# A change to a kernel

A Trainium2 kernel in raw Bass for eight cores. Each change is traced through the code before it is run; then its result is given, and at the end why.

## The inputs

From the reference program:

~~~python
D_MODEL = 1024
BATCH = 16
SEQ = 2048
DEPTH = 1
CHUNK = 64
MLSTM_HEADS = 4
MLSTM_HEAD_DIM = 256
MLSTM_DIM = MLSTM_HEADS * MLSTM_HEAD_DIM
FOX_HEADS = 16
FOX_HEAD_DIM = 64
FOX_DIM = FOX_HEADS * FOX_HEAD_DIM
Q_BLOCK = 128
FFN_DIM = 2816
CONV_WIDTH = 3
EPS = 1e-6
IN_SPLITS = (MLSTM_DIM, MLSTM_DIM, MLSTM_DIM, MLSTM_DIM, MLSTM_HEADS, MLSTM_HEADS,
             FOX_DIM, FOX_DIM, FOX_DIM, FOX_HEADS, D_MODEL, D_MODEL)
IN_COLS = sum(IN_SPLITS)
def setup_inputs(seed: int = 0) -> dict:
    key = jax.random.key(seed)
    ks = jax.random.split(key, 24)
    def nrm(k, shape, scale):
        return jax.random.normal(k, shape, jnp.float32) * scale
    L = DEPTH
    return {
        "x": nrm(ks[0], (BATCH, SEQ, D_MODEL), 1.0),
        "c": nrm(ks[1], (BATCH, D_MODEL), 1.0),
        "w_ada": nrm(ks[2], (L, D_MODEL, 6 * D_MODEL), 0.02),
        "b_ada": nrm(ks[3], (L, 6 * D_MODEL), 0.01),
        "norm1_w": 1.0 + nrm(ks[4], (L, D_MODEL), 0.02),
        "w_in": nrm(ks[5], (L, D_MODEL, IN_COLS), D_MODEL ** -0.5),
        "b_mlstm_i": nrm(ks[6], (L, MLSTM_HEADS), 0.1),
        "b_mlstm_f": jnp.linspace(3.0, 6.0, MLSTM_HEADS, dtype=jnp.float32) + nrm(ks[7], (L, MLSTM_HEADS), 0.1),
        "mlstm_norm_w": 1.0 + nrm(ks[8], (L, MLSTM_DIM), 0.02),
        "b_fox_f": jnp.linspace(1.0, 5.0, FOX_HEADS, dtype=jnp.float32) + nrm(ks[9], (L, FOX_HEADS), 0.1),
        "fox_q_norm_w": 1.0 + nrm(ks[10], (L, FOX_HEAD_DIM), 0.02),
        "fox_k_norm_w": 1.0 + nrm(ks[11], (L, FOX_HEAD_DIM), 0.02),
        "w_branch_mlstm": nrm(ks[12], (L, MLSTM_DIM, D_MODEL), MLSTM_DIM ** -0.5),
        "w_branch_fox": nrm(ks[13], (L, FOX_DIM, D_MODEL), FOX_DIM ** -0.5),
        "w_out": nrm(ks[14], (L, D_MODEL, D_MODEL), D_MODEL ** -0.5),
        "norm2_w": 1.0 + nrm(ks[15], (L, D_MODEL), 0.02),
        "w_up": nrm(ks[16], (L, D_MODEL, 2 * FFN_DIM), D_MODEL ** -0.5),
        "conv_w": nrm(ks[17], (L, CONV_WIDTH, 2 * FFN_DIM), CONV_WIDTH ** -0.5),
        "conv_b": nrm(ks[18], (L, 2 * FFN_DIM), 0.01),
        "w_down": nrm(ks[19], (L, FFN_DIM, D_MODEL), FFN_DIM ** -0.5),
    }
~~~

## The kernel

This version passes the check below. Parts that the changes do not touch are left out, as marked.

~~~python
import contextlib
import itertools
import numpy as np
import concourse.bass as bass
import concourse.mybir as mybir
from concourse.bass_utils import run_bass_kernel_spmd
F32 = mybir.dt.float32
BF16 = mybir.dt.bfloat16
AF = mybir.ActivationFunctionType
ALU = mybir.AluOpType
NCORES = 8
S = 2048
NB = 16
D = 1024
KC = 8
FF = 2816
NF = 22
EPS = 1e-6
O_MQ, O_MK, O_MV, O_MO, O_MI, O_MF = 0, 1024, 2048, 3072, 4096, 4100
O_FQ, O_FK, O_FV, O_FF, O_GA, O_GB = 4104, 5128, 6152, 7176, 7192, 8216
H_ = 4
B2, H4, P8, J16 = range(2), range(4), range(8), range(NB)
# ... lines 23 to 36 stand in the diff
QK = [("q", 0), ("q", 1), ("q", 2), ("q", 3), ("k", 0), ("k", 1), ("k", 2), ("k", 3)]
def group_at(N, off):
    p, n = (N - off) // 40 + 1, (N - off) % 40
    if N - off < -40 or p > 7 or n % 10 not in (0, 3):
        return None
    return p, 2 * (n // 10) + (n % 10 == 3)
class Sig:
    def __init__(self, nc, st, name, keys):
        self.h = st.enter_context(nc.semaphore(name))
        self.at = {k: i + 1 for i, k in enumerate(keys)}
        self.step = 1
    def __getitem__(self, k):
        return self.at[k]
class Landed:
    def __init__(self, nc, st, name, per=1):
        self.h = st.enter_context(nc.semaphore(name))
        self.per = per
    def nth(self, n):
        return 16 * self.per * n
def prod(*a):
    return list(itertools.product(*a))
def build_program():
# ... lines 59 to 87 left out
    w_bf_v = w_bf.rearrange("(k p) n -> p k n", p=128)
    w_out_v = w_out.rearrange("(k p) n -> p k n", p=128)
    w_up_v = w_up.rearrange("(k p) n -> p k n", p=128)
    w_down_v = w_down.rearrange("(k p) n -> p k n", p=128)
    with contextlib.ExitStack() as st0:
        def SB(st, name, shape, dt):
            return st.enter_context(nc.sbuf_tensor(name, list(shape), dt))
        bkp = [st0.enter_context(nc.psum_tensor(f"bkp{i}", [128, 1024], F32)) for i in range(4)]
        bk = [bkp[i // 2][:, (i % 2) * 512:(i % 2 + 1) * 512] for i in range(8)]
        def bkb(i):
            return bk[i][:].bitcast(BF16)
        ident_bf = SB(st0, "ident_bf", [128, 128], BF16)
# ... lines 100 to 105 stand in the diff
        cT_sb = SB(st0, "cT_sb", [128, KC, 2], F32)
        sc = SB(st0, "sc", [128, KC, 2], BF16)
        badaT = SB(st0, "badaT", [128, 48], F32)
        n1w = SB(st0, "n1w", [128, KC], F32)
        n2w = SB(st0, "n2w", [128, KC], F32)
        mnw = SB(st0, "mnw", [128, KC], F32)
        bi = SB(st0, "bi", [4, 1], F32)
        nbf20 = SB(st0, "nbf20", [20, 1], F32)
        fqw_s = SB(st0, "fqw_s", [128, 1], F32)
        fkw_s = SB(st0, "fkw_s", [128, 1], F32)
        convw = SB(st0, "convw", [128, 44, 3], F32)
        convb = SB(st0, "convb", [128, 44], F32)
        adaT = SB(st0, "adaT", [128, 48, 2], F32)
        a1 = SB(st0, "a1", [128, KC, 2], F32)
        a2 = SB(st0, "a2", [128, KC, 2], F32)
        grow = SB(st0, "grow", [2, 2048], F32)
        wi = SB(st0, "wi", [128, KC, 4], BF16)
        wf = SB(st0, "wf", [128, KC, 20], BF16)
        with contextlib.ExitStack() as st:
            wa = [SB(st, f"wa{i}", [128, KC, 512], BF16) for i in range(4)]
        hT = SB(st0, "hT", [128, KC, S], BF16)
# ... lines 127 to 141 left out
        SB(st0, "hold", [128, 6144], BF16)
# ... lines 143 to 147 left out
        with contextlib.ExitStack() as st:
            xs[0] = [SB(st, f"xs0{i}", [128, D], F32) for i in range(3)]
            norm_bufs(st, "a", 0, NB)
            ones = [SB(st, f"ones{i}", [3, S], BF16) for i in range(2)]
# ... lines 152 to 177 left out
            oS = SB(st, "oS", [128, 8, 258], F32)
            hmtm = [SB(st, f"hmtm{i}", [128, 4, 256], BF16) for i in range(2)]
            junk4 = SB(st, "junk4", [128, 256], BF16)
            DTa = SB(st, "DTa", [128, S], F32)
            Eba = SB(st, "Eba", [128, S], F32)
            ktm = [SB(st, "ktm0", [128, NB, 256], BF16), ktm1]
            vA = [SB(st, "vA0", [128, NB, 258], BF16), vA1]
            STb = [SB(st, "STb0", [128, S], BF16), STb1]
            kT = SB(st, "kT", [128, 2, S], BF16)
            qT = [SB(st, "qT0", [128, 2, S], BF16), qT1]
        Xm = ipre
        hfT = SB(st2, "hfT", [128, KC, S], BF16)
# ... lines 190 to 196 stand in the diff
            with contextlib.ExitStack() as sta_:
# ... lines 198 to 204 stand in the diff
            wo = [SB(st, "wo0", [128, KC, 512], BF16)]
        with contextlib.ExitStack() as st:
            wo.append(SB(st, "wo1", [128, KC, 512], BF16))
            sg = [SB(st, f"sg{i}", [128, 512], F32) for i in range(2)]
        with contextlib.ExitStack() as st5:
            mgT = SB(st5, "mgT", [128, KC, S], BF16)
            wot = SB(st5, "wot", [128, KC, D], BF16)
            with contextlib.ExitStack() as st:
                w5 = {nm: [SB(st, f"w5{nm}0", [128, KC, 256], BF16)] for nm in W5}
                for nm in W5:
                    w5[nm].append(SB(st, f"w5{nm}1", [128, KC, 256], BF16))
            with contextlib.ExitStack() as st:
# ... lines 217 to 231 left out
            g2bc = SB(st, "g2bc", [128, D], F32)
            gT = SB(st, "gT", [128, NF, 1024], BF16)
            cg = [SB(st, f"cg{i}", [128, 1024], F32) for i in range(2)]
            hal = SB(st, "hal", [128, 44, 2], F32)
            hc = SB(st, "hc", [128, 44, 2], F32)
            hx = SB(st, "hx", [128, 44], F32)
            xq = [SB(st, f"xq{i}", [128, D], F32) for i in range(2)]
            ot = [SB(st, f"ot{i}", [128, D], F32) for i in range(2)]
        SS, MD, M2, VAR, FAC = range(5)
        w5src = {"bm": (w_bm_v, 0), "bf": (w_bf_v, 0), "ga": (w_in_v, O_GA), "gb": (w_in_v, O_GB)}
        def sig(name, keys):
            return Sig(nc, st0, name, keys)
# ... lines 244 to 250 stand in the diff
        l_ar = [landed(f"l_ar{i}") for i in range(4)]
        s_sc = sig("s_sc", ["sc"])
        s_ada = sig("s_ada", ["first"] + [*range(8)])
        s_adaT = sig("s_adaT", ["s0", "s1", "a0", "a1", "g0", "g1", "g2", "g3", "r0", "r1"])
        l_xs = {b: [landed(f"l_xs{b}{i}") for i in range(3)] for b in B2}
        l_xr = [landed(f"l_xr{i}") for i in range(2)]
        l_st1 = [landed(f"l_st1{i}") for i in range(3)]
        nkeys = [(b, t, j) for b in B2 for t in NG for j in J16]
        s_nsq = sig("s_nsq", nkeys)
        s_nln = sig("s_nln", nkeys)
        s_nst = sig("s_nst", nkeys)
# ... lines 262 to 265 left out
        s_pr2 = sig("s_pr2", prod(B2, J16))
        s_x1m = sig("s_x1m", prod(B2, J16))
        s_x1 = sig("s_x1", prod(B2, J16))
        s_gb = sig("s_gb", prod(B2, range(2), range(2)))
        s_gbc = sig("s_gbc", prod(B2, range(2), range(2)))
# ... lines 271 to 273 left out
        s_gmm = sig("s_gmm", prod(B2, range(4), "if"))
        s_gev = sig("s_gev", prod(B2, range(4), "if"))
        s_spl = sig("s_spl", B2)
        s_gd = sig("s_gd", [(b, n) for b in B2 for n in ("F", "A", "G0", "G", "X", "At", "Xt", "GB", "TW", "TD", "n0", "d0", "n1", "d1", "n2")])
        s_gtp = sig("s_gtp", prod(B2, "AXG"))
        l_mw = {n: landed(f"l_m{n}") for n in "qkv"}
        s_one = sig("s_one", B2)
        s_stA = sig("s_stA", prod(B2, "WDE"))
        ht4 = prod(B2, H4, range(4))
# ... lines 283 to 286 left out
        s_mpj = sig("s_mpj", prod(B2, H4, range(24)))
        s_mev = sig("s_mev", prod(B2, H4, range(24)))
# ... lines 289 to 293 left out
        s_upd = sig("s_upd", prod(B2, H4, range(NB - 1), range(2)))
        s_C = sig("s_C", prod(B2, H4, range(1, NB), range(2)))
        s_Cb = sig("s_Cb", prod(B2, H4, range(1, NB)))
        s_o = sig("s_o", prod(B2, H4, J16))
        s_oS = sig("s_oS", prod(B2, H4, J16))
        s_ss = sig("s_ss", prod(B2, H4, J16))
        s_den = sig("s_den", prod(B2, H4, range(4), ("m1", "md", "m2", "var")))
        s_var = sig("s_var", prod(B2, H4, range(4), ("ln", "fac")))
        s_hm = sig("s_hm", ht4)
        s_ht = sig("s_ht", ht4)
        s_hte = sig("s_hte", ht4)
# ... lines 305 to 311 stand in the diff
        s_fraw = sig("s_fraw", fqk)
        s_fss = sig("s_fss", fqk)
        s_fln = sig("s_fln", fqk)
        s_frs = sig("s_frs", fqk)
        s_fst = sig("s_fst", fqk)
        s_fv = sig("s_fv", prod(B2, P8, range(4)))
        att = prod(B2, range(320))
# ... lines 319 to 325 stand in the diff
        l_wo = [landed(f"l_wo{i}") for i in range(2)]
        s_og = sig("s_og", ct)
        s_sg = sig("s_sg", ct)
        s_hg = sig("s_hg", ct)
        l_w5 = {n: [landed(f"l_w5{n}{i}") for i in range(2)] for n in ("bm", "bf", "ga", "gb")}
        l_wot = landed("l_wot", 2)
        s_br = sig("s_br", [(*k, n) for k in ct for n in ("bm", "bf", "ga", "gb")])
        s_bs = sig("s_bs", [(*k, n) for k in ct for n in ("ga", "gb")])
        s_bt = sig("s_bt", [(*k, n) for k in ct for n in ("t1", "t2", "mg")])
        l_wug = [landed(f"l_wug{i}") for i in range(2)]
        l_wuv = [landed(f"l_wuv{i}") for i in range(2)]
        l_wdn = landed("l_wdn", 6)
        ft = prod(B2, range(2), range(NF))
# ... lines 339 to 344 left out
        s_hc = sig("s_hc", prod(B2, ("w1", "x", "w", "c0")))
        s_dn = sig("s_dn", prod(B2, J16))
        s_om = sig("s_om", prod(B2, J16))
        s_ot = sig("s_ot", prod(B2, J16))
# ... lines 349 to 355 left out
        def pe_program(e):
# ... lines 357 to 363 left out
            def transposes(b, t, j):
# ... lines 365 to 367 left out
                for hf, cs in ((0, range(NA[t])), (1, range(NA[t], KC))):
# ... lines 369 to 371 left out
                    for i, c in enumerate(cs):
                        m = e.transpose(out=bkb(tb[hf])[:, i * 128:(i + 1) * 128], in_=xb[:, c * 128:(c + 1) * 128], identity=ident_bf[:])
                    m.then_inc(s_tp.h, 1)
            def gate_rows(b, g):
                for hf in range(2):
                    group(bk[6 + hf][:], [(sel[0:2, b * 128:(b + 1) * 128], grow[0:2, g * 1024 + hf * 512:g * 1024 + (hf + 1) * 512])], s_gb.h)
            def gates(b):
                e.wait_ge(l_wi.h, l_wi.nth(b + 1))
                e.wait_ge(l_wf.h, l_wf.nth(b + 1))
# ... lines 381 to 386 left out
            def gate_columns(b):
                e.wait_ge(s_gev.h, s_gev[b, 3, "f"])
                e.wait_ge(s_gd.h, s_gd[b, "A"])
                for j in range(NB):
                    m = e.transpose(out=bk[0][:, j * 4:(j + 1) * 4], in_=Am[0:4, j * 128:(j + 1) * 128], identity=ident_f[0:4, 0:4])
                m.then_inc(s_gtp.h, 1)
                e.wait_ge(s_gd.h, s_gd[b, "X"])
                for j in range(NB):
                    m = e.transpose(out=bk[1][:, j * 4:(j + 1) * 4], in_=Xm[0:4, j * 128:(j + 1) * 128], identity=ident_f[0:4, 0:4])
                m.then_inc(s_gtp.h, 1)
                for h in H4:
                    m = group(bk[2][:, h * 17:(h + 1) * 17], [(sel[0:4, h * 128:(h + 1) * 128], Grow[0:4, 0:S + 1:128])])
                m.then_inc(s_gtp.h, 1)
            def prep(b, n):
                sl = n % 2
                def proj(pj, w_, c, t):
                    if pj >= 2:
                        e.wait_ge(s_mev.h, s_mev[b, n, pj - 2])
                    elif n >= 1:
# ... lines 406 to 421 left out
                for t in range(4):
                    if t == 0:
                        e.wait_ge(l_mw["k"].h, l_mw["k"].nth(4 * b + n + 1))
                    yield from proj(2 * t, wk, 0, t)
                    yield from proj(2 * t + 1, wk, 1, t)
                for t in range(4):
                    if t >= 1:
                        e.wait_ge(s_dtE.h, s_dtE[b, n, t - 1])
                    elif n >= 1:
                        e.wait_ge(s_kte.h, s_kte[b, n - 1, 3])
                    group(bk[4], [(sel[0:4, n * 128:(n + 1) * 128], Grow[0:4, 1 + t * 512:1 + (t + 1) * 512])], s_Gb.h)
                    yield
                    if t == 0:
                        e.wait_ge(l_mw["q"].h, l_mw["q"].nth(4 * b + n + 1))
# ... lines 436 to 438 left out
                for t in range(4):
# ... lines 440 to 443 left out
                    for jj in range(4):
                        j = t * 4 + jj
                        for c in range(2):
                            m = e.transpose(out=bkb(4)[:, jj * 256 + c * 128:jj * 256 + (c + 1) * 128], in_=kT[:, c, j * 128:(j + 1) * 128], identity=ident_bf[:])
# ... lines 448 to 458 left out
                    if t == 0:
                        e.wait_ge(l_mw["v"].h, l_mw["v"].nth(4 * b + n + 1))
                    yield from proj_v(16 + 2 * t, 2 * t)
                    yield from proj_v(17 + 2 * t, 2 * t + 1)
            def heads(b, stream):
                def upd(h, j):
# ... lines 465 to 467 left out
                    for c in range(2):
                        if j >= 1:
                            e.wait_ge(s_C.h, s_C[b, h, j, c])
                        elif h >= 1:
                            e.wait_ge(s_C.h, s_C[b, h - 1, NB - 1, c])
                        group(bk[c][:, 0:257], [(ktm[sl][:, j, c * 128:(c + 1) * 128], vA[sl][:, j, 0:257])], s_upd.h)
                def output(h, j):
# ... lines 475 to 480 left out
                    elif h >= 1:
                        e.wait_ge(s_oS.h, s_oS[b, h - 1, 14 + j])
                    ps = bk[2 + j % 2][:, 0:257]
                    if j == 0:
                        group(ps, [(STb[sl][:, js], vA[sl][:, j, 0:257])], s_o.h)
                    else:
                        e.wait_ge(s_qE.h, s_qE[b, h, j // 4])
                        e.wait_ge(s_Cb.h, s_Cb[b, h, j])
                        group(ps, [(STb[sl][:, js], vA[sl][:, j, 0:257])] + [(qT[sl][:, c, js], Cb[j % 2][:, c, 0:257]) for c in range(2)], s_o.h)
                def turn(h, g):
# ... lines 491 to 495 left out
                    elif (h, g) == (0, 0):
                        e.wait_ge(s_STb.h, s_STb[b, 0, 3])
                    for c in range(2):
                        for jj in range(4):
                            m = e.transpose(out=bkb(5)[:, c * 512 + jj * 128:c * 512 + (jj + 1) * 128], in_=hmtm[g % 2][:, jj, c * 128:(c + 1) * 128], identity=ident_bf[:])
# ... lines 501 to 508 left out
                for h in H4:
                    fill, steps = (prep(b, h + 1), [(2, 2)] * NB) if h + 1 < 4 else (stream, LAST)
                    for j in range(NB):
                        if j < NB - 1:
                            upd(h, j)
                        for _ in range(steps[j][0]):
                            next(fill, None)
                        output(h, j)
                        for _ in range(steps[j][1]):
                            next(fill, None)
                        if j == 2 and h >= 1:
                            turn(h - 1, 3)
                        elif j % 4 == 2 and j >= 6:
                            turn(h, j // 4 - 1)
                turn(3, 3)
# ... lines 524 to 559 stand in the diff
                    B, r = n // 10, n % 10
                    sl, nw = p % 2, 4 * b + p // 2 + 1
                    if r < 6:
                        i = 2 * B + (r >= 3)
                        l_, t = QK[i]
                        w_ = (wq2, wk2)[l_ == "k"][sl]
                        ps = bk[6 + (3 * B + (r >= 3)) % 2]
                        if r == 0:
                            e.wait_ge(l_fw[l_][sl].h, l_fw[l_][sl].nth(nw))
                            if B:
                                e.wait_ge(s_fln.h, s_fln[b, p, 2 * B - 1])
                            elif p:
# ... lines 572 to 574 left out
                        elif r == 3:
                            if B:
                                e.wait_ge(s_fv.h, s_fv[b, p, B - 1])
                            elif p:
                                e.wait_ge(s_fv.h, s_fv[b, p - 1, 3])
                            else:
                                e.wait_ge(s_mev.h, s_mev[b, 3, 23])
                        for k in ((0, 1, 2), (3, 4, 5), (6, 7), (0, 1, 2), (3, 4), (5, 6, 7))[r]:
                            m = e.matmul(ps, lhsT=w_[:, k, :], rhs=hT[:, k, t * 512:(t + 1) * 512], start=(k == 0), stop=(k == KC - 1))
                        if k == KC - 1:
                            m.then_inc(s_fpj.h, 1)
                    else:
                        if r == 6:
                            e.wait_ge(l_fw["v"][sl].h, l_fw["v"][sl].nth(nw))
                            e.wait_ge(s_fln.h, s_fln[b, p, 2 * B])
                        jj = r - 6
                        j = B * 4 + jj
                        m = group(bk[6 + (3 * B + 2) % 2][:, jj * 128:(jj + 1) * 128], [(hT[:, k, j * 128:(j + 1) * 128], wv2[sl][:, k, :]) for k in range(KC)])
                        if jj == 3:
                            m.then_inc(s_fpj.h, 1)
                def squares(p, i):
                    e.wait_ge(s_fsq.h, s_fsq[b, p, i])
                    e.wait_ge(s_fraw.h, s_fraw[b, p, i])
                    group(bk[6 + (3 * (i // 2) + i % 2) % 2], [(bdones[:], sq[i % 2][:])], s_fss.h)
                for N in range(-40, 320):
# ... lines 600 to 607 left out
                    if b == 0 and N in ADA_N:
                        i = ADA_N.index(N)
                        e.wait_ge(l_ar[i].h, l_ar[i].nth(1))
                        if i >= 2:
                            e.wait_ge(s_adaT.h, s_adaT[f"g{i - 2}"])
                        else:
                            e.wait_ge(s_fv.h, s_fv[b, 7, 3])
# ... lines 615 to 617 left out
            def o_gate(b):
                for c in range(KC):
                    half, cl = c // 4, (c % 4) * 128
                    if b == 0 and c >= 4:
                        i = c - 4
                        e.wait_ge(l_ar[i].h, l_ar[i].nth(2))
# ... lines 624 to 626 left out
                    if c % 4 == 0:
                        e.wait_ge(l_wo[half].h, l_wo[half].nth(b + 1))
# ... lines 629 to 633 left out
            def branch(b):
                for c in range(KC):
                    c2, cl = c // 2, (c % 2) * 128
                    sl = c2 % 2
                    for t in range(4):
# ... lines 639 to 641 left out
                        for q, (nm, src) in enumerate((("bm", hmT), ("bf", hfT), ("ga", hT), ("gb", hT))):
                            if c % 2 == 0 and t == 0:
                                e.wait_ge(l_w5[nm][sl].h, l_w5[nm][sl].nth(2 * b + c2 // 2 + 1))
                            if n5 >= 2:
                                pc, pt = divmod(n5 - 2, 4)
# ... lines 647 to 651 left out
            def out_proj(b):
# ... lines 653 to 659 left out
                e.wait_ge(l_wot.h, l_wot.nth(b + 1))
# ... lines 661 to 667 left out
            def mlp(b):
                gate_rows(b, 1)
                for half in range(2):
                    for f in range(NF):
                        u_ = half * (NF // 2) + f // 2
                        sl, fl = u_ % 2, (f % 2) * 128
                        if f % 2 == 0:
                            n = b * 11 + u_ // 2 + 1
                            e.wait_ge(l_wug[sl].h, l_wug[sl].nth(n))
                            e.wait_ge(l_wuv[sl].h, l_wuv[sl].nth(n))
                        for q, (n, w_) in enumerate((("g", wug), ("v", wuv))):
# ... lines 679 to 681 left out
                            elif half == 1:
                                e.wait_ge(s_om.h, s_om[b, 4 + pr])
                            elif pr == 3:
# ... lines 685 to 689 left out
                    if half == 0:
                        e.wait_ge(l_wdn.h, l_wdn.nth(b + 1))
# ... lines 692 to 713 left out
            e.wait_ge(s_const.h, s_const["ones"])
            e.wait_ge(s_sc.h, 1)
            for i in range(4):
                e.wait_ge(l_wa[i].h, l_wa[i].nth(1))
# ... lines 718 to 738 left out
        def act_program(e):
            def stats(b, t, j, x_ap):
# ... lines 741 to 747 left out
                e.activation(out=stt[t, b][s2][:, 2:3], in_=stt[t, b][s2][:, 1:2], func=AF.Exp, scale=-0.5).then_inc(s_nst.h, 1)
            def evac(b, t, j, aX, sh0):
                e.wait_ge(s_tp.h, s_tp[b, t, j, 0])
                tb = 4 + j % 2 if t == "a" else 6
                for c in range(NA[t]):
                    m = e.activation(out=hT[:, c, j * 128:(j + 1) * 128], in_=bkb(tb)[:, c * 128:(c + 1) * 128], func=AF.Identity,
                                     bias=adaT[:, sh0 + c, b:b + 1], scale=aX[:, c, b:b + 1])
                m.then_inc(s_evA.h, 1)
            def gates(b):
                for t in range(4):
                    ts_ = slice(t * 512, (t + 1) * 512)
                    e.wait_ge(s_gmm.h, s_gmm[b, t, "i"])
                    e.activation(out=ipre[:, ts_], in_=bk[t % 2][0:4, :], func=AF.Identity, bias=bi[:, 0:1]).then_inc(s_gev.h, 1)
                    e.wait_ge(s_gmm.h, s_gmm[b, t, "f"])
                    e.activation(out=spl[:, ts_], in_=bk[2 + t % 2][0:20, :], func=AF.Exp, bias=nbf20[:, 0:1], scale=-1.0).then_inc(s_gev.h, 1)
                e.wait_ge(s_gev.h, s_gev[b, 3, "f"])
                e.activation(out=spl[:], in_=spl[:], func=AF.Ln, bias=1.0).then_inc(s_spl.h, 1)
            def gate_factors(b):
                e.wait_ge(s_gd.h, s_gd[b, "TW"])
                e.activation(out=WA[:], in_=TW[:], func=AF.Exp).then_inc(s_stA.h, 1)
                e.wait_ge(s_gd.h, s_gd[b, "TD"])
                e.activation(out=DC[:], in_=TD[:], func=AF.Exp).then_inc(s_stA.h, 1)
                e.activation(out=EX[:], in_=X_tm[:].rearrange("p (j h) -> p h j", h=4), func=AF.Exp).then_inc(s_stA.h, 1)
            def prep(b, n):
                sl = n % 2
                def evac(pj, dst, scl):
                    yield
                    e.wait_ge(s_mpj.h, s_mpj[b, n, pj])
                    e.activation(out=dst, in_=bk[6 + pj % 2], func=AF.Identity, scale=scl).then_inc(s_mev.h, 1)
                    yield
                def evac_v(pj, j2):
                    yield
                    e.wait_ge(s_mpj.h, s_mpj[b, n, pj])
                    e.activation(out=vA[sl][:, j2 * 2:j2 * 2 + 2, 0:256], in_=bk[6 + pj % 2].rearrange("p (j c) -> p j c", c=256), func=AF.Identity).then_inc(s_mev.h, 1)
# ... lines 782 to 789 left out
                for t in range(4):
# ... lines 791 to 794 left out
                    for jj in range(4):
                        j = 4 * t + jj
                        m = e.activation(out=DTa[:, j * 128:(j + 1) * 128], in_=bk[4][:, jj * 128:(jj + 1) * 128], func=AF.Exp, bias=A_tm[:, j * 4 + n:j * 4 + n + 1], scale=-1.0)
                    m.then_inc(s_dtD.h, 1)
                    for jj in range(4):
                        j = 4 * t + jj
                        m = e.activation(out=Eba[:, j * 128:(j + 1) * 128], in_=bk[4][:, jj * 128:(jj + 1) * 128], func=AF.Exp, bias=GB[:, n, j:j + 1], scale=-1.0)
# ... lines 802 to 812 left out
            def heads(b, stream):
                def state(h, j):
# ... lines 815 to 817 left out
                    elif h >= 1:
                        e.wait_ge(s_o.h, s_o[b, h - 1, NB - 1])
                    e.activation(out=Cb[j % 2][:, :, 0:257], in_=Cf[j % 2][:], func=AF.Identity).then_inc(s_Cb.h, 1)
# ... lines 821 to 825 left out
                def factor(h, g):
# ... lines 827 to 831 left out
                    e.activation(out=sh[:, FAC, gs], in_=sh[:, VAR, gs], func=AF.Exp, scale=-0.5).then_inc(s_var.h, 1)
                def normed(h, g):
# ... lines 834 to 836 left out
                    elif h >= 1:
                        e.wait_ge(s_ht.h, s_ht[b, h - 1, g + 2])
                    for jj in range(4):
                        j = 4 * g + jj
                        m = e.activation(out=hmtm[g % 2][:, jj, :], in_=oS[:, j % 8, 0:256], func=AF.Identity, scale=sta[h % 2][:, FAC, j:j + 1])
# ... lines 842 to 849 left out
                e.wait_ge(l_np.h, l_np.nth(b + 1))
                for h in H4:
                    fill, steps = (prep(b, h + 1), [(2, 2)] * NB) if h + 1 < 4 else (stream, LAST)
                    for j in range(NB):
                        if j < NB - 1:
                            state(h, j + 1)
                        for _ in range(sum(steps[j])):
                            next(fill, None)
                        square(h, j)
                        if j % 4 == 0 and (h, j) != (0, 0):
                            factor(*((h, j // 4 - 1) if j else (h - 1, 3)))
                        if j % 4 == 1 and (h, j) != (0, 1):
                            normed(*((h, j // 4 - 1) if j > 1 else (h - 1, 3)))
                factor(3, 3)
# ... lines 864 to 874 stand in the diff
                        e.wait_ge(s_fss.h, s_fss[b, p, i] - 2)
                    e.activation(out=sq[i % 2][:], in_=bk[6 + (3 * (i // 2) + i % 2) % 2], func=AF.Square).then_inc(s_fsq.h, 1)
                def root_ln(p, i):
                    e.wait_ge(s_fss.h, s_fss[b, p, i])
                    if p or i >= 2:
                        e.wait_ge(s_fst.h, s_fst[b, p, i] - 2)
                    e.activation(out=rs[i % 2][:], in_=bk[6 + (3 * (i // 2) + i % 2) % 2], func=AF.Ln, bias=EPS, scale=1.0 / 64).then_inc(s_fln.h, 1)
                def root_exp(p, i):
                    e.wait_ge(s_fln.h, s_fln[b, p, i])
                    e.activation(out=rs[i % 2][:], in_=rs[i % 2][:], func=AF.Exp, scale=-0.5).then_inc(s_frs.h, 1)
# ... lines 885 to 890 stand in the diff
                        square(*group_at(N, 3))
# ... lines 892 to 897 stand in the diff
                        n = c * 4 + t
                        e.wait_ge(s_og.h, s_og[b, c, t])
                        if n >= 2:
                            e.wait_ge(s_hg.h, s_hg[b, (n - 2) // 4, (n - 2) % 4])
                        e.activation(out=sg[n % 2][:], in_=bk[n % 4][:], func=AF.Sigmoid).then_inc(s_sg.h, 1)
            def branch(b):
                for c in range(KC):
                    for t in range(4):
                        n5 = c * 4 + t
                        pb0 = (n5 % 2) * 4
                        for q, (nm, dst) in enumerate((("ga", sga), ("gb", sgb))):
# ... lines 909 to 912 left out
            def mlp(b):
                def first_tap(half, f, n, q, cbuf):
# ... lines 915 to 919 left out
                    e.activation(out=cbuf[f % 2][:], in_=bkp[2 * (f % 2) + q][:], func=AF.Identity, bias=convb[:, w_:w_ + 1], scale=convw[:, w_, 2:3]).then_inc(s_c.h, 1)
# ... lines 921 to 930 left out
                if b == 0:
                    for jj in range(9):
                        for j in (2 * jj, 2 * jj + 1):
                            if j < NB:
                                e.wait_ge(l_xs[1][j % 3].h, l_xs[1][j % 3].nth(j // 3 + 1))
# ... lines 936 to 938 left out
            e.wait_ge(l_small.h, l_small.nth(1))
            e.activation(out=sc[:], in_=cT_sb[:], func=AF.Silu).then_inc(s_sc.h, 1)
            for j in range(NB + 8):
                if j < NB:
                    e.wait_ge(l_xs[0][j % 3].h, l_xs[0][j % 3].nth(j // 3 + 1))
# ... lines 944 to 969 left out
        def dve_program(e):
# ... lines 971 to 988 left out
            def gates(b):
# ... lines 990 to 1008 left out
                e.wait_ge(s_gd.h, s_gd[b, "n0"])
# ... lines 1010 to 1042 left out
            def heads(b, stream):
                def carry(h, j):
                    for c in range(2):
                        e.wait_ge(s_upd.h, s_upd[b, h, j, c])
                        if c == 0:
                            if j >= 2:
                                e.wait_ge(s_Cb.h, s_Cb[b, h, j - 1])
                            elif h >= 1:
# ... lines 1051 to 1084 left out
                e.wait_ge(l_np.h, l_np.nth(b + 1))
                for h in H4:
                    fill, steps = (prep(b, h + 1), [(2, 2)] * NB) if h + 1 < 4 else (stream, LAST)
                    for j in range(NB):
                        if j < NB - 1:
                            carry(h, j)
                        for _ in range(steps[j][0]):
                            next(fill, None)
                        out_copy(h, j)
                        for _ in range(steps[j][1]):
                            next(fill, None)
                        if j % 4 == 0 and (h, j) != (0, 0):
                            variance(*((h, j // 4 - 1) if j else (h - 1, 3)))
                        if j == 2 and h >= 1:
                            turned(h - 1, 3)
                        elif j % 4 == 2 and j >= 6:
                            turned(h, j // 4 - 1)
# ... lines 1102 to 1109 stand in the diff
                    if n >= 3:
                        e.wait_ge(s_fst.h, s_fst[b, p, i] - 3)
                    e.tensor_copy(out=raw[n % 3][:], in_=bk[6 + (3 * (i // 2) + i % 2) % 2]).then_inc(s_fraw.h, 1)
                def normed(p, i):
                    l_, t = QK[i]
                    aug, wcol = ((qaug, fqw_s), (kaug, fkw_s))[l_ == "k"]
                    e.wait_ge(s_frs.h, s_frs[b, p, i])
                    e.wait_ge(s_fraw.h, s_fraw[b, p, i])
                    if p >= 2 and i == 0:
                        e.wait_ge(s_fs.h, s_fs[b, 40 * (p - 2) + 39])
                    for hh in range(2):
                        pr = slice(hh * 64, hh * 64 + 64)
                        m = e.scalar_tensor_tensor(out=aug[p % 2][hh][0:64, t * 512:(t + 1) * 512], in0=raw[(8 * p + i) % 3][pr, :], scalar=wcol[pr, 0:1], in1=rs[i % 2][pr, :],
                                                   op0=ALU.mult, op1=ALU.mult)
                    m.then_inc(s_fst.h, 1)
                def value_copy(p, B):
# ... lines 1126 to 1160 stand in the diff
                    if group_at(N, 8):
                        normed(*group_at(N, 8))
                    if n % 10 == 0 and -40 < N <= 280:
                        value_copy((N - 1) // 40 + 1, (N - 1) % 40 // 10)
                    for off in (1, 2, 3):
                        q, m_ = divmod(N - off, 40)
                        if N - off >= 0 and m_ in UNIT_END:
                            if off < 3:
                                reciprocal(q, UNIT_END[m_], off - 1)
                            else:
                                divide(q, UNIT_END[m_])
                    yield
# ... lines 1173 to 1198 left out
            def residual(b, j):
# ... lines 1200 to 1202 left out
                if j >= 3:
                    e.wait_ge(l_st1[s3].h, l_st1[s3].nth((5 + (s3 == 0)) * b + (j - 3) // 3 + 1))
                e.tensor_tensor(out=x1[s3][:], in0=bkp[s3][:], in1=g1bc[:], op=ALU.mult).then_inc(s_x1m.h, 1)
                e.wait_ge(l_xr[sl].h, l_xr[sl].nth(n // 2 + 1))
                e.wait_ge(s_x1m.h, s_x1m[b, j])
                e.tensor_tensor(out=x1[s3][:], in0=x1[s3][:], in1=xr[sl][:], op=ALU.add).then_inc(s_x1.h, 1)
            def mlp(b):
# ... lines 1210 to 1217 left out
                def tap1(half, f, n, q, cbuf):
                    w_, ps, c_ = f + q * NF, bkp[2 * (f % 2) + q], cbuf[f % 2]
                    e.wait_ge(s_c.h, s_c[b, half, f, n])
                    if half == 0:
                        e.tensor_copy(out=hal[:, w_, :], in_=ps[:, 1022:1024])
                    e.scalar_tensor_tensor(out=c_[:, 1:1024], in0=ps[:, 0:1023], scalar=convw[:, w_, 1:2], in1=c_[:, 1:1024],
# ... lines 1224 to 1226 left out
                def tap0(half, f, n, q, cbuf):
                    w_, ps, c_ = f + q * NF, bkp[2 * (f % 2) + q], cbuf[f % 2]
# ... lines 1229 to 1231 left out
                    e.scalar_tensor_tensor(out=c_[:, 2:1024], in0=ps[:, 0:1022], scalar=convw[:, w_, 0:1], in1=c_[:, 2:1024],
                                           op0=ALU.mult, op1=ALU.add).then_inc(s_t0.h, 1)
                for half in range(2):
# ... lines 1235 to 1248 left out
                    for jj in range(8):
# ... lines 1250 to 1255 left out
                        if n >= 2:
                            e.wait_ge(l_so[sl].h, l_so[sl].nth(n // 2))
                        e.tensor_tensor(out=ot[sl][:], in0=bkp[jj % (4 - 2 * half)][:], in1=g2bc[:], op=ALU.mult).then_inc(s_om.h, 1)
                        e.wait_ge(l_xq[sl].h, l_xq[sl].nth(n // 2 + 1))
# ... lines 1260 to 1263 left out
            e.wait_ge(l_small.h, l_small.nth(1))
# ... lines 1265 to 1295 left out
                    if j < NB:
                        residual(b, j)
                    if 1 <= j <= NB:
                        scale_x(b, "b", j - 1, x1[(j - 1) % 3][:])
                    if j >= 2:
                        evac(b, "b", j - 2, a2, 24)
                stage_end(e, stage_no(b, 6))
                mlp(b)
                stage_end(e, stage_no(b, 7))
        def pool_program(e):
            def load(dst, src, sem):
# ... lines 1307 to 1312 stand in the diff
            e.wait_ge(s_const.h, s_const["ident_f"])
            e.tensor_copy(out=ident_bf[:], in_=ident_f[:]).then_inc(s_const.h, 1)
            e.affine_select(out=mask01[:], in_=tmpc[:, 0:128], pattern=[[1, 128]], compare_op=ALU.is_ge, fill=0.0, base=0, channel_multiplier=-1).then_inc(s_const.h, 1)
            e.wait_ge(s_const.h, s_const["mask01"])
            e.tensor_scalar(out=maskb[:], in0=mask01[:], scalar1=-1.0, scalar2=30000.0, op0=ALU.add, op1=ALU.mult).then_inc(s_const.h, 1)
            e.memset(bdones[:], 0.0).then_inc(s_const.h, 1)
            e.wait_ge(s_const.h, s_const["bd0"])
            e.memset(bdones[0:64, 0:64], 1.0).then_inc(s_const.h, 1)
            e.memset(bdones[64:128, 64:128], 1.0).then_inc(s_const.h, 1)
            e.affine_select(out=sel[:].rearrange("p (h j) -> p h j", j=128), in_=tmpc[0:4, :].rearrange("p (h j) -> p h j", j=128),
                            pattern=[[-1, 4], [0, 128]], compare_op=ALU.is_equal, fill=0.0, base=0, channel_multiplier=1).then_inc(s_const.h, 1)
            for i in range(2):
                m = e.memset(ones[i][:], (1.0, -1.0)[i])
            m.then_inc(s_const.h, 1)
            def gate_and_head_weights(b):
                load(wi[:], w_in_v[:, :, O_MI:O_MI + 4], l_wi)
                load(wf[:, :, 0:4], w_in_v[:, :, O_MF:O_MF + 4], l_wf)
                load(wf[:, :, 4:20], w_in_v[:, :, O_FF:O_FF + 16], l_wf)
                for n, t_, o in (("k", wk, O_MK), ("q", wq, O_MQ), ("v", wv, O_MV)):
                    load(t_[:], w_in_v[:, :, o:o + 256], l_mw[n])
            e.wait_ge(s_xn.h, s_xn[0, "a", 9])
            gate_and_head_weights(0)
            stage_end(e, stage_no(0, 1))
            for b in B2:
                for h in H4:
# ... lines 1338 to 1360 left out
                if b == 0:
                    e.wait_ge(s_fst.h, s_fst[b, 7, 7])
                    e.wait_ge(s_fo.h, s_fo[b, 279])
# ... lines 1364 to 1414 left out
        def sp_program(e):
# ... lines 1416 to 1418 left out
            for j in range(NB):
# ... lines 1420 to 1422 left out
                if j == 2:
# ... lines 1424 to 1426 left out
                    e.wait_ge(s_const.h, s_const["ones"])
                    for i in range(2):
                        e.dma_start(out=one_d[i], in_=ones[i][:]).then_inc(l_one.h, 16)
            e.wait_ge(l_one.h, l_one.nth(1))
            stage_end(e, stage_no(0, 1))
            for b in B2:
                e.wait_ge(s_gd.h, s_gd[b, "n2"])
                e.dma_start(out=np_d[b], in_=NP_[:]).then_inc(l_np.h, 16)
                e.wait_ge(l_np.h, l_np.nth(b + 1))
                def aug_rows(p):
# ... lines 1437 to 1439 left out
                    for hh in range(2):
                        h = 2 * p + hh
                        if p < 2:
                            e.dma_start(out=qaug[s_][hh][64:67, :], in_=one_d[0]).then_inc(l_augc[s_].h, 16)
                            e.dma_start(out=kaug[s_][hh][67:70, :], in_=one_d[1]).then_inc(l_augc[s_].h, 16)
                        e.dma_start(out=kaug[s_][hh][64:67, :], in_=np_d[b, 4 + h]).then_inc(l_aug[s_][hh].h, 16)
                        e.dma_start(out=qaug[s_][hh][67:70, :], in_=np_d[b, 4 + h]).then_inc(l_aug[s_][hh].h, 16)
# ... lines 1447 to 1464 left out
                for i in range(3):
                    e.wait_ge(l_st1[i].h, l_st1[i].nth((5 + (i == 0)) * (b + 1)))
# ... lines 1467 to 1484 left out
                for i in range(2):
                    e.wait_ge(l_so[i].h, l_so[i].nth(8 * (b + 1)))
# ... lines 1487 to 1539 left out
~~~

## The check

Each version is built for the chip and then run in the instruction-level simulator with its race detector on. The run must end, and the outputs must be finite and agree with the reference within bounds. A version can fail by a data race, a semaphore race, a deadlock, NaN or inf, wrong values, a read of memory that it has not written, or a refusal by the build. The simulator fills memory that was never written with NaN and refuses most reads of bytes that still belong to an earlier tile.

## Change 1, to the kernel above

~~~diff
--- before.py
+++ after.py
@@ -23,14 +23,7 @@
 NG = ("a", "b")
 W5 = ("bm", "bf", "ga", "gb")
 NA = {"a": 2, "b": 4}
-ATT = []
-for g_ in range(4):
-    for hh_ in range(2):
-        n0_ = len(ATT)
-        for a_ in range(2 * g_):
-            ATT.append((g_, hh_, n0_, [(2 * a_, 0, 0), (2 * a_ + 1, 0, 512)]))
-        ATT.append((g_, hh_, n0_, [(4 * g_, 0, 0), (4 * g_ + 1, 128, 512)]))
-        ATT.append((g_, hh_, n0_, [(4 * g_ + 2, 256, 0), (4 * g_ + 3, 384, 256)]))
+ATT = [(g_, i_, max(0, i_ - 4 * g_) * 128) for g_ in range(4) for i_ in range(4 * g_ + 4)]
 UNIT_END = {3: 0, 11: 1, 23: 2, 39: 3}
 ADA_N = (295, 302, 309, 316)
 LAST = [(1, 2 - j_ % 2) for j_ in range(15)] + [(0, 0)]
@@ -100,6 +93,7 @@
         ident_f = SB(st0, "ident_f", [128, 128], F32)
         maskb = SB(st0, "maskb", [128, 128], BF16)
         mask01 = SB(st0, "mask01", [128, 128], F32)
+        ones64 = SB(st0, "ones64", [128, 64], BF16)
         bdones = SB(st0, "bdones", [128, 128], BF16)
         sel = SB(st0, "sel", [4, 512], F32)
         tmpc = SB(st0, "tmpc", [128, 512], F32)
@@ -190,7 +184,7 @@
         with contextlib.ExitStack() as st:
             qaug1 = [SB(st, f"qaug1{i}", [128, S], BF16) for i in range(2)]
             kaug1 = [SB(st, f"kaug1{i}", [128, S], BF16) for i in range(2)]
-            vaug1 = SB(st, "vaug1", [128, NB, 3, 64], BF16)
+            vaug1 = SB(st, "vaug1", [128, NB, 2, 64], BF16)
             pT = [SB(st, f"pT{i}", [128, 1024], BF16) for i in range(3)]
             oF = [SB(st, f"oF{i}", [128, 512], F32) for i in range(2)]
             rden = [SB(st, f"rden{i}", [128, 512], F32) for i in range(2)]
@@ -198,7 +192,7 @@
                 ar = [SB(sta_, f"ar{i}", [128, KC, 512], BF16) for i in range(4)]
             qaug = [[SB(st, f"qaug0{i}", [128, S], BF16) for i in range(2)], qaug1]
             kaug = [[SB(st, f"kaug0{i}", [128, S], BF16) for i in range(2)], kaug1]
-            vaug = [SB(st, "vaug0", [128, NB, 3, 64], BF16), vaug1]
+            vaug = [SB(st, "vaug0", [128, NB, 2, 64], BF16), vaug1]
             raw = [SB(st, f"raw{i}", [128, 512], F32) for i in range(3)]
             rs = [SB(st, f"rs{i}", [128, 512], F32) for i in range(2)]
             sq = [SB(st, f"sq{i}", [128, 512], BF16) for i in range(2)]
@@ -244,7 +238,7 @@
         def landed(name, per=1):
             return Landed(nc, st0, name, per)
         s_stage = st0.enter_context(nc.semaphore("s_stage"))
-        s_const = sig("s_const", ["tmpc", "ident_f", "ident_bf", "mask01", "maskb", "bd0", "bd1", "bdones", "sel", "ones"])
+        s_const = sig("s_const", ["ones64", "tmpc", "ident_f", "ident_bf", "mask01", "maskb", "bd0", "bd1", "bdones", "sel", "ones"])
         l_small = landed("l_small", 11)
         l_bg = landed("l_bg", 4)
         l_wa = [landed(f"l_wa{i}") for i in range(4)]
@@ -305,7 +299,6 @@
         l_fw = {n: [landed(f"l_f{n}{i}") for i in range(2)] for n in "qkv"}
         l_aug = [[landed(f"l_aug{s}{i}", 2) for i in range(2)] for s in range(2)]
         l_augc = [landed(f"l_augc{s}", 4) for s in range(2)]
-        s_fini = sig("s_fini", prod(B2, range(2)))
         fqk = prod(B2, P8, range(8))
         s_fpj = sig("s_fpj", [(b, p, *r) for b in B2 for p in P8 for B in range(4) for r in (("qk", 2 * B), ("qk", 2 * B + 1), ("v", B))])
         s_fsq = sig("s_fsq", fqk)
@@ -319,7 +312,8 @@
         s_fs = sig("s_fs", att)
         s_fp = sig("s_fp", att)
         s_fo = sig("s_fo", att)
-        s_fcp = sig("s_fcp", prod(B2, P8, range(4), range(2)))
+        s_foc = sig("s_foc", prod(B2, P8, range(4)))
+        s_fdc = sig("s_fdc", prod(B2, P8, range(4)))
         s_frd = sig("s_frd", prod(B2, P8, range(4), range(2)))
         s_fh = sig("s_fh", prod(B2, P8, range(4)))
         ct = prod(B2, P8, range(4))
@@ -524,36 +518,34 @@
             def fox(b):
                 def scores(N):
                     p, n = divmod(N, 40)
-                    g, hh, n0, blocks = ATT[n]
-                    qa, ka = qaug[p % 2][hh], kaug[p % 2][hh]
-                    if n == n0:
+                    g, i, qo = ATT[n]
+                    if i == 0:
                         e.wait_ge(s_fst.h, s_fst[b, p, 4 + g])
                         if g == 0:
-                            e.wait_ge(l_aug[p % 2][hh].h, l_aug[p % 2][hh].nth(4 * b + p // 2 + 1))
+                            for hh in range(2):
+                                e.wait_ge(l_aug[p % 2][hh].h, l_aug[p % 2][hh].nth(4 * b + p // 2 + 1))
                             e.wait_ge(l_augc[p % 2].h, l_augc[p % 2].nth(b + 1))
                     if N >= 2:
                         e.wait_ge(s_fp.h, s_fp[b, N - 2])
-                    ps = bkp[N % 2]
-                    for i, qo, col in blocks:
-                        diag = i >= 4 * g
-                        m = e.matmul(ps[:, col:col + 512 - qo], lhsT=ka[0:70, i * 128:(i + 1) * 128], rhs=qa[0:70, 512 * g + qo:512 * g + 512], start=True, stop=not diag)
+                    diag = i >= 4 * g
+                    for hh in range(2):
+                        ps = bk[2 * (N % 2) + hh]
+                        m = e.matmul(ps[:, 0:512 - qo], lhsT=kaug[p % 2][hh][0:70, i * 128:(i + 1) * 128], rhs=qaug[p % 2][hh][0:70, 512 * g + qo:512 * g + 512], start=True, stop=not diag)
                         if diag:
-                            m = e.matmul(ps[:, col:col + 128], lhsT=ident_bf[:], rhs=maskb[:], start=False, stop=True)
+                            m = e.matmul(ps[:, 0:128], lhsT=ident_bf[:], rhs=maskb[:], start=False, stop=True)
                     m.then_inc(s_fs.h, 1)
                 def values(N):
                     p, n = divmod(N, 40)
-                    g, hh, n0, blocks = ATT[n]
-                    va = vaug[p % 2]
+                    g, i, qo = ATT[n]
                     e.wait_ge(s_fp.h, s_fp[b, N])
-                    if n == n0:
-                        e.wait_ge(s_fini.h, s_fini[b, p % 2])
+                    if i == 0:
                         e.wait_ge(s_fv.h, s_fv[b, p, g])
-                        if g >= 1:
-                            e.wait_ge(s_fcp.h, s_fcp[b, p, g - 1, hh])
-                        elif p >= 1:
-                            e.wait_ge(s_fcp.h, s_fcp[b, p - 1, 3, hh])
-                    for i, qo, col in blocks:
-                        m = e.matmul(bk[4 + hh][:, qo:512], lhsT=va[:, i, hh:hh + 2, :], rhs=pT[N % 3][:, col:col + 512 - qo], start=(i == 0), stop=(i == 4 * g + 3))
+                        if (p, g) != (0, 0):
+                            e.wait_ge(s_foc.h, s_foc[b, p, g] - 1)
+                            e.wait_ge(s_fdc.h, s_fdc[b, p, g] - 1)
+                    for bank, ws in ((4, [vaug[p % 2][:, i, hh, :] for hh in range(2)]), (5, [ones64[:]] * 2)):
+                        for hh in range(2):
+                            m = e.matmul(bk[bank][64 * hh:64 * hh + 64, qo:512], lhsT=ws[hh], rhs=pT[N % 3][:, 512 * hh:512 * hh + 512 - qo], start=(i == 0), stop=(i == 4 * g + 3))
                     m.then_inc(s_fo.h, 1)
                 def project(N):
                     p, n = N // 40 + 1, N % 40
@@ -864,11 +856,18 @@
                 normed(3, 3)
             def fox(b):
                 def soft(N):
-                    w = 1024 if ATT[N % 40][3][0][0] < 4 * ATT[N % 40][0] else (896, 384)[ATT[N % 40][3][0][1] > 0]
+                    w = 512 - ATT[N % 40][2]
                     e.wait_ge(s_fs.h, s_fs[b, N])
                     if N >= 3:
                         e.wait_ge(s_fo.h, s_fo[b, N - 3])
-                    e.activation(out=pT[N % 3][:, 0:w], in_=bkp[N % 2][:, 0:w], func=AF.Exp).then_inc(s_fp.h, 1)
+                    e.activation(out=pT[N % 3][:].rearrange("p (h c) -> p h c", c=512)[:, :, 0:w], in_=bkp[N % 2][:].rearrange("p (h c) -> p h c", c=512)[:, :, 0:w], func=AF.Exp).then_inc(s_fp.h, 1)
+                def output_copy(N):
+                    p, n = divmod(N, 40)
+                    g = ATT[n][0]
+                    e.wait_ge(s_fo.h, s_fo[b, N])
+                    if (p, g) >= (0, 2):
+                        e.wait_ge(s_fh.h, s_fh[b, p, g] - 2)
+                    e.activation(out=oF[g % 2][:], in_=bk[4], func=AF.Identity).then_inc(s_foc.h, 1)
                 def square(p, i):
                     e.wait_ge(s_fpj.h, s_fpj[b, p, "qk", i])
                     if p or i >= 2:
@@ -885,6 +884,8 @@
                 for N in range(-40, 320):
                     if N >= 0:
                         soft(N)
+                    if N >= 1 and (N - 1) % 40 in UNIT_END:
+                        output_copy(N - 1)
                     if group_at(N, 6):
                         root_ln(*group_at(N, 6))
                     if group_at(N, 3):
@@ -892,6 +893,7 @@
                     if group_at(N, 7):
                         root_exp(*group_at(N, 7))
                     yield
+                output_copy(319)
             def o_gate(b):
                 for c in range(KC):
                     for t in range(4):
@@ -1102,8 +1104,6 @@
                 variance(3, 3)
                 turned(3, 3)
             def fox(b):
-                def value_ones(slot):
-                    e.memset(vaug[slot][:, :, 1, :], 1.0).then_inc(s_fini.h, 1)
                 def raw_copy(p, i):
                     e.wait_ge(s_fsq.h, s_fsq[b, p, i])
                     n = 8 * p + i
@@ -1126,35 +1126,31 @@
                     e.wait_ge(s_fpj.h, s_fpj[b, p, "v", B])
                     if p >= 2 and B == 0:
                         e.wait_ge(s_fo.h, s_fo[b, 40 * (p - 2) + 39])
-                    e.tensor_copy(out=vaug[p % 2][:, B * 4:B * 4 + 4, 0:3:2, :], in_=bk[6 + (3 * B + 2) % 2].rearrange("p (j h c) -> p j h c", h=2, c=64)).then_inc(s_fv.h, 1)
+                    e.tensor_copy(out=vaug[p % 2][:, B * 4:B * 4 + 4, :, :], in_=bk[6 + (3 * B + 2) % 2].rearrange("p (j h c) -> p j h c", h=2, c=64)).then_inc(s_fv.h, 1)
                 def unit_copy(N):
                     p, n = divmod(N, 40)
-                    g, hh, n0, blocks = ATT[n]
-                    ol, dl = 64 * hh, 64 - 64 * hh
+                    g = ATT[n][0]
                     e.wait_ge(s_fo.h, s_fo[b, N])
                     if (p, g) >= (0, 2):
                         e.wait_ge(s_fh.h, s_fh[b, p, g] - 2)
-                    e.tensor_copy(out=rden[g % 2][ol:ol + 64, :], in_=bk[4 + hh][dl:dl + 64, :])
-                    e.tensor_copy(out=oF[g % 2][ol:ol + 64, :], in_=bk[4 + hh][ol:ol + 64, :]).then_inc(s_fcp.h, 1)
+                    e.tensor_copy(out=rden[g % 2][:], in_=bk[5]).then_inc(s_fdc.h, 1)
                 def reciprocal(p, g, hf):
                     cs = slice(hf * 256, (hf + 1) * 256)
-                    e.wait_ge(s_fcp.h, s_fcp[b, p, g, 1])
+                    e.wait_ge(s_fdc.h, s_fdc[b, p, g])
                     e.reciprocal(out=rden[g % 2][:, cs], in_=rden[g % 2][:, cs]).then_inc(s_frd.h, 1)
                 def divide(p, g):
                     e.wait_ge(s_frd.h, s_frd[b, p, g, 1])
+                    e.wait_ge(s_foc.h, s_foc[b, p, g])
                     e.tensor_tensor(out=hfT[:, p, g * 512:(g + 1) * 512], in0=oF[g % 2][:], in1=rden[g % 2][:], op=ALU.mult).then_inc(s_fh.h, 1)
-                value_ones(0)
                 for N in range(-40, 320 + 4):
                     p, n = divmod(N, 40)
-                    if N == -2:
-                        value_ones(1)
                     if b == 0 and N - 2 in ADA_N:
                         i = ADA_N.index(N - 2)
                         e.wait_ge(s_ada.h, s_ada[i])
                         if i == 0:
                             e.wait_ge(l_bg.h, l_bg.nth(1))
                         e.tensor_tensor(out=grow[:, i * 512:(i + 1) * 512], in0=bk[6 + i % 2][0:2, :], in1=grow[:, i * 512:(i + 1) * 512], op=ALU.add).then_inc(s_adaT.h, 1)
-                    if 0 <= N < 320 and (n == 39 or ATT[n + 1][2] == n + 1):
+                    if 0 <= N < 320 and (n in UNIT_END):
                         unit_copy(N)
                     if group_at(N, 3):
                         raw_copy(*group_at(N, 3))
@@ -1307,6 +1303,8 @@
                 e.dma_start(out=dst, in_=src).then_inc(sem.h, 16)
             for i in range(4):
                 load(wa[i][:], w_ada_v[:, :, i * 512:(i + 1) * 512], l_wa[i])
+            e.memset(ones64[:], 1.0).then_inc(s_const.h, 1)
+            e.wait_ge(s_const.h, s_const["ones64"])
             e.memset(tmpc[:], 1.0).then_inc(s_const.h, 1)
             e.wait_ge(s_const.h, s_const["tmpc"])
             e.affine_select(out=ident_f[:], in_=tmpc[:, 0:128], pattern=[[-1, 128]], compare_op=ALU.is_equal, fill=0.0, base=0, channel_multiplier=1).then_inc(s_const.h, 1)
~~~

### Trace

1. Hunks in order.
- `ATT`: 40 entries (g, i, qo); a step now covers one key block for both heads.
- `ones64` [128,64] BF16 in `st0`.
- `vaug1`, `vaug[0]`: 3 to 2 slots of 64.
- `s_const`: new first key.
- `s_fini` dropped; `s_fcp` becomes `s_foc` and `s_fdc`.
- PE `scores`: banks 2*(N%2)+hh. PE `values`: bank 4 outputs, bank 5 denominators, heads at partitions 0 and 64.
- ACT `soft`: two-run pattern; new `output_copy` (bank 4 to `oF`).
- DVE: `value_ones` gone, `value_copy` dense, `unit_copy` bank 5 to `rden`, `divide` waits on `s_foc`.
- Pool: memset of `ones64`.

2. `ATT` counts 4+8+12+16 = 40, with ends at 3, 11, 23, 39, which are the keys of `UNIT_END`. Entry 0 is (0,0,0), entry 2 is (0,2,256), entry 39 is (3,15,384). Every i == 0 entry has qo = 0, so `start=(i == 0)` covers all 512 columns.

3. Scores and exp. For N=2, `bk[0]` and `bk[1]` are the halves of `bkp[0]`; width is 512-256 = 256. `soft` takes w = 256 from each half, and `values` reads `pT[N % 3][:, 512 * hh:512 * hh + 512 - qo]`, exactly those columns. The mask goes on columns 0:128, the diagonal block. PE reuse of `bkp[N%2]` waits on `s_fp[b, N - 2]`; `pT` reuse waits on `s_fo[b, N - 3]`. No unwritten element is read.

4. Do two accumulation groups in one bank clear each other? Head 0 writes partitions 0-63, head 1 writes 64-127. The Trainium skill's PSUM page says the first matmul clears bits over the bank on only the quadrants it writes, and groups in different quadrants are independent. M = 64 at start partition 64 is a legal column position. This closes; the same holds for bank 5.

5. Constants. Pool memsets `ones64`, increments, waits for value 1, then memsets `tmpc`. All other waits use keys, so they shift by one together. PE waits `s_const["ones"]`, the last key, before any use. The increments agree with 11 keys.

6. Unit end. `s_fo[b,3]` rides on the last bank 5 matmul, and the TensorE page says matmuls complete in program order, so bank 4 is finished too. ACT copies bank 4, DVE copies bank 5: different banks. The next group waits `s_foc[b, p, g] - 1` and `s_fdc[b, p, g] - 1`; for (0,1) these are the values for (0,0). `oF[g%2]` and `rden[g%2]` reuse waits `s_fh - 2`. `divide` waits for both `s_frd` and `s_foc`.

7. Could the new ACT wait make a cycle? At ACT step 4, `output_copy(3)` follows `soft(4)`. PE must reach values(3), which with a lag of one or two steps needs at most `s_fp[3]`, already issued. PE's wait at r == 6 needs root_ln of the same step, but ACT blocks at steps 4, 12, 24 and 40 modulo 40, and none ends in 6. At step 40, r == 0 follows the root_ln of step 39. No cycle shows. DVE already had unit copies at 3, 11, 23 and 39.

8. Space and aliases. The two `vaug` buffers lose 2048 bytes per partition each, `ones64` adds 128. From the end of `rden`: qaug0 8192, kaug0 8192, vaug0 4096, raw 6144, rs 4096, sq 2048, total 32768. `ar` also spans 32768, so `sq` now falls inside `ar[3]`; before, it began at its end. Pool's wait on `s_fst[b, 7, 7]` comes after squares(7,7), through `s_fss`, `s_fln`, `s_frs`, so that closes. `qaug0` also starts 2048 bytes earlier relative to the earlier scopes; what lies there in head 3 depends on omitted allocations, so nothing is decided.

9. First use of bank 5. Before: hh = 1 began at entry 2, so bank 5 was first written by values(2). Now values(0) writes it. Who used bank 5 last? PE `turn(3, 3)` transposes into `bkb(5)`, and DVE `turned(3, 3)` is its paired drain, marked by `s_hte`. Does values(0) wait for that drain? Its waits are `s_fp[b,0]` and `s_fv[b,0,0]`; for (p,g) = (0,0) the `s_foc`/`s_fdc` waits are skipped.

10. DVE positions. `LAST` sums to 15 + 23 = 38 steps, so N = -40..-3 run inside head 3, then `turned(3, 3)`, then N = -2 on. `s_fv[b,0,0]` comes from `value_copy` at N = -30. `s_fp[b,0]` needs `s_fs[b,0]`, whose scores(0) needs `s_fst[b,0,4]`, made by `normed` at N = -12 (n = 20, offset 8). All precede `turned(3, 3)`. PE passing turn(3,3) proves only that DVE's statistics are done, not the final drain.

11. Does another PE wait intervene? project(3) has r == 3, p = 1: `e.wait_ge(s_fv.h, s_fv[b, p - 1, 3])`, i.e. `s_fv[b,0,3]`, made by DVE at N = 0, after `turned(3, 3)`. In the old order values(2), a step or two behind scores(2), could sit behind project(3) and inherit that order. values(0), one or two steps behind scores(0), comes before project(3). project(6) waits only on ACT and DMA signals. squares(1,0) waits `s_fraw[b,1,0]`, made at DVE N = 3, also too late. ACT's root_ln(0,7) at N = -1 waits `s_fst` of (0,5), DVE N = -9, again too early.

12. The omitted loop body (600-607) and the PE main loop (718-738) hold the exact lag and any wait between heads and the rest of the stream. On the printed lines, a PE write of bank 5 and a DVE read of it have no edge. The PSUM page makes TensorE write against VectorE read of one bank and quadrant a collision. In time, the drain probably finishes before the first exp does, but nothing printed orders it.

13. Removed `s_fini`: its only visible waiter is gone, and every slot of the smaller `vaug` is written by `value_copy` behind `s_fv`. The removed memset at N = -2 took no other wait with it.

14. Weighing: arithmetic, shapes, flags and group handshakes close. The open place is bank 5, entered two steps earlier and ahead of the wait at project(3). The forecast is a data race on that bank at the handover from `turned(3, 3)` to values(0), with an omitted explicit wait as the main way to a pass; the shifted `qaug0` is a lesser risk of the same kind.

Verdict before the run: it fails with a data race (chance of passing: 40 in 100).

### Result

The version passed the check. It also gave the right result on a Trainium2 chip.

## Why change 1 passed

A near version failed with a data race:

~~~text
RaceCondition: Serialization hazard (Pool instruction with Q7 core 0 writing SBUF partitions 64-79 then Pool instruction with Q7 core 4 writing SBUF partitions 64-79): the earlier instruction is Pool instruction #16 and engine Pool is only synchronized with Pool instructions through #14 when the current instruction issues; two Q7 cores both reading, or both writing, the same 16 SBUF partitions at the same time can corrupt data and hang the Pool engine (seen on trn2 hardware). Make the Pool engine wait for the earlier instruction's completion before it issues the current one.
Earlier instruction:
[cut]
~~~

From that version to this one:

~~~diff
--- before.py
+++ after.py
@@ -239,5 +239,5 @@
             return Landed(nc, st0, name, per)
         s_stage = st0.enter_context(nc.semaphore("s_stage"))
-        s_const = sig("s_const", ["tmpc", "ident_f", "ident_bf", "mask01", "maskb", "bd0", "bd1", "bdones", "sel", "ones64", "ones"])
+        s_const = sig("s_const", ["ones64", "tmpc", "ident_f", "ident_bf", "mask01", "maskb", "bd0", "bd1", "bdones", "sel", "ones"])
         l_small = landed("l_small", 11)
         l_bg = landed("l_bg", 4)
@@ -1304,4 +1304,6 @@
             for i in range(4):
                 load(wa[i][:], w_ada_v[:, :, i * 512:(i + 1) * 512], l_wa[i])
+            e.memset(ones64[:], 1.0).then_inc(s_const.h, 1)
+            e.wait_ge(s_const.h, s_const["ones64"])
             e.memset(tmpc[:], 1.0).then_inc(s_const.h, 1)
             e.wait_ge(s_const.h, s_const["tmpc"])
@@ -1318,6 +1320,4 @@
             e.affine_select(out=sel[:].rearrange("p (h j) -> p h j", j=128), in_=tmpc[0:4, :].rearrange("p (h j) -> p h j", j=128),
                             pattern=[[-1, 4], [0, 128]], compare_op=ALU.is_equal, fill=0.0, base=0, channel_multiplier=1).then_inc(s_const.h, 1)
-            e.memset(ones64[:], 1.0).then_inc(s_const.h, 1)
-            e.wait_ge(s_const.h, s_const["ones64"])
             for i in range(2):
                 m = e.memset(ones[i][:], (1.0, -1.0)[i])
~~~

The fragile place is where Pool fills `ones64`. Q7 cores count from an operand's start partition (a settled fact). So `e.memset(bdones[64:128, 64:128], 1.0)` has core 0 on partitions 64-79, while a 128-partition memset from partition 0 has core 4 there. The message states the rule: Pool must wait for the first before issuing the second.

The near version put `e.memset(ones64[:], 1.0)` after the `bdones` memsets and the `sel` select, and waited only afterwards. The last wait before it was for `bd0`. The wait on `bd0` covers the full-width `bdones` memset, and the upper `bdones` memset is the second memset after that one, which fits #14 and #16. Before the next wait only `sel`, on 4 partitions, and `ones64` follow, so `ones64` is the current instruction.

Here `e.memset(ones64[:], 1.0).then_inc(s_const.h, 1)` comes first, before any Pool compute instruction with a shifted start. Nothing earlier can conflict, and the wait on `s_const["ones64"]` precedes `tmpc`. Of the constants only `sel` (4 partitions) and `ones` (3) come after the upper `bdones` memset, both core 0 on low partitions. The shifted memset itself follows the wait on `bd0`, which covers the full-width instructions before it. The first key in `s_const` matches the new order; PE's wait on "ones" still covers all 11 increments.

The trace in hindsight. Step 5 looked at the one fragile place but only as a semaphore count: "The increments agree with 11 keys." It never mapped Q7 cores for `bdones[64:128, 64:128]` against the full-width `ones64`; the printed Pool order shows why the early placement is safe.

The forecast itself came from steps 9 to 12. Their printed arithmetic holds: `LAST` gives 38 steps, and `normed` for i = 4 runs at N = -12. But step 11 treated the order of values(0) and project(3) as known, and step 12 admitted that the PE loop body and main loop are left out, yet step 14 still turned a missing printed edge into a race. Step 11 also passed over project(0), whose wait under `elif p:` is among the lines left out (572 to 574). The body of the drain `turned`, its partner signal and the values lag are not printed either, so nothing there established a fault. The passing run reports no bank 5 race; the printed lines do not show which edge orders it.

To carry over. When a full-width Pool memset is added among Pool instructions that start at partition 64, map the Q7 cores from each start partition and check that a wait separates any two that put different cores on the same 16 partitions.
